# A change to a kernel

A Trainium2 kernel in Tile. Each change is traced through the code before it is run; then its result is given, and at the end why.

## The inputs

From the reference program:

~~~python
D_MODEL = 2048
BATCH = 1
SEQ = 512
DEPTH = 1
DEC_BATCH = 8
DEC_SEQ = 8
PAST_LEN = 2048
PAGE_SIZE = 128
N_HEADS = 32
N_KV_HEADS = 8
HEAD_DIM = 64
Q_PER_KV = N_HEADS // N_KV_HEADS
ATTN_WIDTH = N_HEADS * HEAD_DIM
KV_WIDTH = N_KV_HEADS * HEAD_DIM
WINDOW = 128
SSM_EXPAND = 2
SSM_WIDTH = SSM_EXPAND * D_MODEL
SSM_HEAD_DIM = 64
SSM_HEADS = SSM_WIDTH // SSM_HEAD_DIM
SSM_GROUPS = 8
HEADS_PER_GROUP = SSM_HEADS // SSM_GROUPS
D_STATE = 128
CONV_W = 4
CONV_DIM = SSM_WIDTH + 2 * SSM_GROUPS * D_STATE
SSD_CHUNK = 128
NORM_EPS = 1e-6
IN_SIZES = (ATTN_WIDTH, KV_WIDTH, KV_WIDTH, ATTN_WIDTH, CONV_DIM, SSM_WIDTH, SSM_HEADS, D_MODEL, D_MODEL)
IN_DIM = sum(IN_SIZES)
kernel_name = "hybrid_swa_sink_alibi_mamba2_gated_merge_step"
_drawn_inputs = setup_inputs
def setup_inputs(seed: int = 0) -> dict:
    key = jax.random.key(seed)
    ks = jax.random.split(key, 20)
    f32 = jnp.float32
    nrm = lambda k, shape, s=1.0: jax.random.normal(k, shape, f32) * s
    dt0 = jnp.exp(jax.random.uniform(ks[10], (DEPTH, SSM_HEADS), f32, math.log(1e-3), math.log(1e-1)))
    return {
        "x_prompt": nrm(ks[0], (BATCH, SEQ, D_MODEL)),
        "x_sample": nrm(ks[1], (DEC_BATCH, DEC_SEQ, D_MODEL)),
        "cache_k": nrm(ks[2], (DEPTH, DEC_BATCH, WINDOW, N_KV_HEADS, HEAD_DIM)),
        "cache_v": nrm(ks[3], (DEPTH, DEC_BATCH, WINDOW, N_KV_HEADS, HEAD_DIM)),
        "state_ssm": nrm(ks[4], (DEPTH, DEC_BATCH, SSM_HEADS, SSM_HEAD_DIM, D_STATE), 0.5),
        "state_conv": nrm(ks[5], (DEPTH, DEC_BATCH, CONV_W - 1, CONV_DIM)),
        "norm_pre": 1.0 + nrm(ks[6], (DEPTH, D_MODEL), 0.05),
        "w_in": nrm(ks[7], (DEPTH, D_MODEL, IN_DIM), D_MODEL ** -0.5),
        "conv_w": nrm(ks[8], (DEPTH, CONV_W, CONV_DIM), CONV_W ** -0.5),
        "conv_b": nrm(ks[9], (DEPTH, CONV_DIM), 0.05),
        "dt_bias": dt0 + jnp.log(-jnp.expm1(-dt0)),
        "a_log": jnp.log(jax.random.uniform(ks[11], (DEPTH, SSM_HEADS), f32, 1.0, 16.0)),
        "d_skip": 1.0 + nrm(ks[12], (DEPTH, SSM_HEADS), 0.1),
        "ssm_norm": 1.0 + nrm(ks[13], (DEPTH, SSM_WIDTH), 0.05),
        "attn_sinks": nrm(ks[14], (DEPTH, N_HEADS), 0.5),
        "w_attn_br": nrm(ks[15], (DEPTH, ATTN_WIDTH, D_MODEL), ATTN_WIDTH ** -0.5),
        "w_ssm_br": nrm(ks[16], (DEPTH, SSM_WIDTH, D_MODEL), SSM_WIDTH ** -0.5),
        "w_out": nrm(ks[17], (DEPTH, D_MODEL, D_MODEL), D_MODEL ** -0.5),
        "norm_post": 1.0 + nrm(ks[18], (DEPTH, D_MODEL), 0.05),
    }
def setup_inputs(seed=0):
    import zlib
    import numpy as np
    out = dict(_drawn_inputs(seed))
    spreads = {}
    factors = {'attn_sinks': 5.843}
    for name, (base, spread) in spreads.items():
        noise = np.random.default_rng([zlib.crc32(name.encode()), seed]).standard_normal(out[name].shape)
        drawn = base * np.exp(spread * noise) if base else spread * noise
        out[name] = __import__('jax').numpy.asarray(drawn.astype(out[name].dtype))
    for name, factor in factors.items():
        out[name] = (out[name] * factor).astype(out[name].dtype)
    return out
~~~

## The kernel

This version passes the check below. Parts that the changes do not touch are left out, as marked.

~~~python
from collections import deque
from contextlib import ExitStack
import numpy as np
import concourse.bacc as bacc
import concourse.bass as bass
import concourse.tile as tile
from concourse import mybir
from concourse.bass_utils import run_bass_kernel_spmd
F32 = mybir.dt.float32
F32R = mybir.dt.float32r
AF = mybir.ActivationFunctionType
ALU = mybir.AluOpType
PSUM = bass.MemoryType.PSUM
DRAM = bass.MemoryType.DRAM
P = 128
D = 2048
KC = 16
TP = 512
TS = 64
T = TP + TS
TH = T // 2
NB = 8
HD = 64
NKV = 8
GQ = 4
NH = 32
SH = 64
SG = 8
NCONV = 48
UK = 8
EPS = 1e-6
FAR = 1e30
Z_A, Z_S, G_A, G_S, KK, VV, QQ, XBC = 0, 16, 48, 64, 80, 84, 88, 104
N_IN = 152
SLOPES = [float(np.exp2(np.float32(-8.0 * (h + 1) / NH))) for h in range(NH)]
C_ID, C_TRI, C_BDT, C_BDO, C_BM, C_II = 0, 128, 256, 320, 384, 388
C_END = 516
A_DP, A_DS, A_SL = 0, 256, 800
A_END = 808
P_NPRE, P_SN, P_NPOST, P_DS = 0, 16, 48, 64
P_DTB, P_AL, P_SK, P_SKR = 96, 160, 224, 256
P_END = 264
def constants():
    c = np.zeros((P, C_END), np.float32)
    c[:, C_ID : C_ID + P] = np.eye(P)
    i = np.arange(P)
    c[:, C_TRI : C_TRI + P] = i[:, None] <= i[None, :]
    t = np.arange(TS)
    same = (t[:, None] // 8) == (t[None, :] // 8)
    c[:TS, C_BDT : C_BDT + TS] = same & (t[:, None] <= t[None, :])
    c[:TS, C_BDO : C_BDO + TS] = same
    r = np.arange(96)
    c[:96, C_BM : C_BM + 4] = ((r[:, None] % 32) // 8) == np.arange(4)[None, :]
    c[:, C_II : C_II + P] = (i[:, None] % TS) == (i[None, :] % TS)
    a = np.zeros((P, A_END), np.float32)
    d = i[:, None] + P - np.arange(2 * P)[None, :]
    a[:, A_DP : A_DP + 2 * P] = np.where((d >= 0) & (d < P), d, FAR)
    b_r, g_r, q_r = i // 32, (i // 8) % 4, i % 8
    kb, ks = np.arange(512) // P, np.arange(512) % P
    d1 = q_r[:, None] + P - ks[None, :]
    d1 = np.where((kb[None, :] == b_r[:, None]) & (d1 < P), d1, FAR)
    nb, ns = np.arange(32) // 8, np.arange(32) % 8
    d2 = q_r[:, None] - ns[None, :]
    d2 = np.where((nb[None, :] == b_r[:, None]) & (d2 >= 0), d2, FAR)
    a[:, A_DS : A_DS + 544] = np.concatenate([d1, d2], axis=1)
    for j in range(NKV):
        a[:, A_SL + j] = [-SLOPES[GQ * j + g] for g in g_r]
    return c, a
def rr(gens):
    gens = list(gens)
    while gens:
        for g in list(gens):
            try:
                next(g)
            except StopIteration:
                gens.remove(g)
                continue
            yield
class Prog:
    def __init__(self, tc, io):
        self.tc, self.nc, self.io = tc, tc.nc, io
        self.bg = deque()
        self.rate = 0.0
        self.credit = 0.0
        self.n = 0
        self.plan, self.tiles, self.di, self.si, self.ui = [], {}, 0, 0, 0
    def nm(self, s):
        self.n += 1
        return f"{s}_{self.n}"
    def t(self, pool, shape, tag, dt=F32, bufs=None):
        kw = {} if bufs is None else {"bufs": bufs}
        return pool.tile(list(shape), dt, tag=tag, name=self.nm(tag), **kw)
    def ps(self):
        return self.t(self.pp, (P, 512), "pb", bufs=4)
    def ld(self, out, src):
        self.nc.sync.dma_start(out, src)
    def st(self, dst, src):
        self.nc.sync.dma_start(dst, src)
    def pump(self):
        self.credit += self.rate
        while self.credit >= 1.0 and self.bg:
            self.credit -= 1.0
            self.step()
    def step(self):
        try:
            next(self.bg[0])
        except StopIteration:
            self.bg.popleft()
    def drain(self):
        while self.bg:
            self.step()
        self.credit = 0.0
    def w_dma(self, upto):
        while self.di < min(upto + 1, len(self.plan)):
            raw = self.t(self.wp, (P, UK * P), "wr", bufs=3)
            self.ld(raw, self.plan[self.di])
            self.tiles[self.di] = raw
            self.di += 1
    def w_split(self, upto):
        nc = self.nc
        while self.si < min(upto + 1, len(self.plan)):
            self.w_dma(self.si)
            raw = self.tiles[self.si]
            wh = self.t(self.wp, (P, UK * P), "wh", F32R, bufs=2)
            wl = self.t(self.wp, (P, UK * P), "wl", F32R, bufs=2)
            nc.scalar.copy(wh, raw)
            nc.vector.tensor_sub(wl, raw, wh.bitcast(F32))
            self.tiles[self.si] = (wh, wl)
            self.si += 1
    def dense(self, evac, m=P):
        nc = self.nc
        ps = self.t(self.pp, (P, 2, 512), "pd", bufs=2)
        k = 0
        while k < KC:
            u = self.ui
            self.ui += 1
            self.w_split(u)
            self.w_dma(u + 2)
            wh, wl = self.tiles.pop(u)
            for kk in range(UK * P // m):
                a = wh[:, kk * m : kk * m + m]
                b = wl[:, kk * m : kk * m + m]
                first, last = k == 0, k == KC - 1
                for wt, xt, s in ((a, self.XH, 0), (a, self.XL, 1), (b, self.XH, 2)):
                    for h in range(2):
                        nc.tensor.matmul(
                            ps[0:m, h, :TH],
                            wt,
                            xt[k][:, h * TH : h * TH + TH],
                            start=first and s == 0,
                            stop=last and s == 2,
                        )
                k += 1
                if kk == 1:
                    self.w_split(u + 1)
                    self.w_dma(u + 3)
                self.pump()
        evac(ps[0:m, :, :TH])
    def operand(self, k, src, scale=None):
        nc = self.nc
        xh = self.t(self.xp, (P, T), f"xh{k}", F32R)
        xl = self.t(self.xp, (P, T), f"xl{k}", F32R)
        if scale is None:
            nc.scalar.copy(xh, src)
            nc.vector.tensor_sub(xl, src, xh.bitcast(F32))
        else:
            nc.scalar.activation(xh, src, AF.Identity, scale=scale)
            nc.vector.scalar_tensor_tensor(xl, src, scale, xh.bitcast(F32), ALU.mult, ALU.subtract)
        self.XH[k], self.XL[k] = xh, xl
    def rstd(self, pool, sq, n, dst):
        nc = self.nc
        ss = self.ps()
        for i in range(4):
            nc.tensor.matmul(ss[:, i : i + 1], sq[:, i * P : i * P + P], self.one, start=True, stop=True)
        nc.tensor.matmul(ss[0:TS, 4:5], sq[:, TP:T], self.one, start=True, stop=True)
        r = self.t(pool, (P, 5), "rs_v", bufs=2)
        nc.vector.memset(r, 1.0)
        nc.vector.tensor_scalar(r[:, 0:4], ss[:, 0:4], 1.0 / n, EPS, ALU.mult, ALU.add)
        nc.vector.tensor_scalar(r[0:TS, 4:5], ss[0:TS, 4:5], 1.0 / n, EPS, ALU.mult, ALU.add)
        rp = self.t(pool, (P, 5), "rs_p", bufs=2)
        nc.gpsimd.tensor_tensor(rp, r, self.mhalf[:, 0:5], ALU.pow)
        b1 = self.ps()
        for i in range(4):
            nc.tensor.matmul(
                b1[:, i * P : i * P + P], rp[:, i : i + 1].broadcast_to([P, P]), self.ident, start=True, stop=True
            )
        b2 = self.ps()
        nc.tensor.matmul(
            b2[:, 0:TS], rp[0:TS, 4:5].broadcast_to([TS, P]), self.ident[0:TS, 0:TS], start=True, stop=True
        )
        nc.scalar.copy(dst[:, 0:TP], b1)
        nc.scalar.copy(dst[:, TP:T], b2[:, 0:TS])
    def run(self):
        nc, io, tc = self.nc, self.io, self.tc
        win = lambda c: [io["win"][2 * c], io["win"][2 * c + 1]]
        pl = self.plan
        for c in range(2):
            pl += win(Z_A + c)
        pl.append(io["wdt"])
        for c in list(range(Z_A + 2, Z_A + 16)) + list(range(Z_S, Z_S + 32)) + list(range(XBC, XBC + NCONV)):
            pl += win(c)
        for jj in range(4):
            for c in [KK + jj, VV + jj] + [QQ + 4 * jj + i for i in range(4)]:
                pl += win(c)
        for c in list(range(G_A, G_A + 16)) + list(range(G_S, G_S + 16)):
            pl += win(c)
        pl += [io["wat"][i] for i in range(32)]
        pl += [io["wss"][i] for i in range(64)]
        pl += [io["wo"][i] for i in range(32)]
        with ExitStack() as es:
            self.cp = es.enter_context(tc.tile_pool(name="cp", bufs=1))
            self.wp = es.enter_context(tc.tile_pool(name="wp", bufs=2))
            self.xp = es.enter_context(tc.tile_pool(name="xp", bufs=1))
            self.rp = es.enter_context(tc.tile_pool(name="rp", bufs=2))
            self.pp = es.enter_context(tc.tile_pool(name="pp", bufs=2, space=PSUM))
            self.dp = es.enter_context(tc.tile_pool(name="dp", bufs=1, space=DRAM))
            self.XH, self.XL = [None] * KC, [None] * KC
            cst = self.t(self.cp, (P, C_END), "cst")
            self.par = self.t(self.cp, (P, P_END), "par")
            self.ld(self.par, io["par"])
            self.ident = cst[:, C_ID : C_ID + P]
            self.tri = cst[:, C_TRI : C_TRI + P]
            self.bdt = cst[0:TS, C_BDT : C_BDT + TS]
            self.bdo = cst[0:TS, C_BDO : C_BDO + TS]
            self.bm = cst[0:96, C_BM : C_BM + 4]
            self.ii = cst[:, C_II : C_II + P]
            self.one = self.t(self.cp, (P, 1), "one")
            nc.vector.memset(self.one, 1.0)
            self.mhalf = self.t(self.cp, (P, 9), "mhalf")
            nc.vector.memset(self.mhalf, -0.5)
            self.RS = self.t(self.cp, (P, T), "RS")
            self.RSv = self.RS.rearrange("p (a b) -> p a b", a=2)
            dt = lambda n, s: self.dp.tile(list(s), F32, tag=n, name=n)
            self.d_za = dt("dza", (16, P, T))
            self.d_a = dt("da", (16, P, T))
            self.d_zs = [dt(f"dzs{i}", (P, T)) for i in range(32)]
            self.d_ga = [dt(f"dga{i}", (P, T)) for i in range(16)]
            self.d_gs = [dt(f"dgs{i}", (P, T)) for i in range(16)]
            self.d_xc = [dt(f"dxc{i}", (P, T)) for i in range(NCONV)]
            self.d_so = [dt(f"dso{i}", (P, T)) for i in range(32)]
            self.d_rs = [dt(f"drs{i}", (2, T)) for i in range(SG)]
            self.d_at = dt("dat", (SH, T))
            with ExitStack() as s2:
                self.setup(s2, cst)
                self.stage2(s2)
            with ExitStack() as s3:
                self.stage3(s3)
            with ExitStack() as s4:
                self.stage4(s4)
            with ExitStack() as s5:
                self.stage5(s5)
    def setup(self, s2, cst):
        nc, io = self.nc, self.io
        p2 = s2.enter_context(self.tc.tile_pool(name="p2", bufs=2))
        self.p2 = p2
        xs = []
        for k in range(KC):
            xr = self.t(p2, (P, T), "xr", bufs=KC)
            self.ld(xr, io["xT"][:, k])
            xs.append(xr)
            if k == 0:
                self.w_dma(0)
            if k == 7:
                self.w_dma(1)
            if k == 11:
                self.ld(cst, io["cst"])
        accs = [None, None]
        for k in range(KC):
            self.operand(k, xs[k], self.par[:, P_NPRE + k : P_NPRE + k + 1])
            if k == 0:
                self.w_split(0)
            if k == 7:
                self.w_split(1)
        for k in range(KC):
            h = k % 2
            if k < 2:
                accs[h] = self.t(p2, (P, T), f"acc{h}", bufs=1)
                nc.scalar.activation(accs[h], xs[k], AF.Square)
            else:
                nc.scalar.activation(xs[k], xs[k], AF.Square)
                (nc.vector if h else nc.gpsimd).tensor_add(accs[h], accs[h], xs[k])
        nc.vector.tensor_add(accs[0], accs[0], accs[1])
        self.acc0 = accs[0]
    def rs_evac(self, ps, dst):
        m = ps.shape[0]
        self.nc.vector.tensor_tensor(dst.rearrange("p (a b) -> p a b", a=2), ps, self.RSv[0:m], ALU.mult)
    def dt_evac(self, pd):
        nc, p, par = self.nc, self.p2, self.par
        raw = self.t(p, (SH, T), "att", bufs=1)
        self.rs_evac(pd, raw)
        tr = self.ps()
        for i in range(5):
            m = P if i < 4 else TS
            nc.tensor.transpose(tr[0:m, i * SH : i * SH + SH], raw[:, i * P : i * P + m], self.ident[0:SH, 0:SH])
        x = self.t(p, (P, 5, SH), "dx", bufs=1)
        nc.vector.memset(x, 0.0)
        for i in range(5):
            m = P if i < 4 else TS
            nc.vector.tensor_add(x[0:m, i], tr[0:m, i * SH : i * SH + SH], par[0:m, P_DTB : P_DTB + SH])
        e = self.t(p, (P, 5, SH), "de", bufs=1)
        nc.vector.scalar_tensor_tensor(e, x, -1.0, x, ALU.mult, ALU.max)
        nc.scalar.activation(e, e, AF.Exp, scale=-1.0)
        d = self.t(p, (P, 5, SH), "dd", bufs=1)
        nc.vector.tensor_scalar(d, e, 2.0, None, ALU.add)
        nc.vector.reciprocal(d, d)
        z = e
        nc.vector.tensor_mul(z, e, d)
        z2 = d
        nc.vector.tensor_mul(z2, z, z)
        q = self.t(p, (P, 5, SH), "dq", bufs=1)
        nc.vector.tensor_scalar(q, z2, 1.0 / 17, None, ALU.mult)
        for c in (15, 13, 11, 9, 7, 5, 3):
            nc.vector.scalar_tensor_tensor(q, q, 1.0 / c, z2, ALU.add, ALU.mult)
        nc.vector.scalar_tensor_tensor(q, q, 1.0, z, ALU.add, ALU.mult)
        nc.vector.tensor_scalar(x, x, 0.0, None, ALU.max)
        self.dt = self.t(self.cp, (P, 5, SH), "dt")
        nc.vector.scalar_tensor_tensor(self.dt, q, 2.0, x, ALU.mult, ALU.add)
# ... lines 318 to 324 left out
    def dt_tail(self):
        nc, p, adt = self.nc, self.p2, self.adt
        cum, last = self.ps(), self.ps()
        a4 = adt[:, 0:4].rearrange("p c h -> p (c h)")
# ... lines 329 to 372 left out
    def stage2(self, s2):
        nc, io, p = self.nc, self.io, self.p2
        par = self.par
        cpar = self.t(p, (P, 5 * NCONV), "cpar", bufs=1)
        scv = self.t(p, (P, NCONV * 24), "scv", bufs=1)
        cvo = self.t(p, (P, NCONV, 27), "cvo", bufs=1)
        L = 3 + TP + 11 * NB
        n = L - 3
        def silu_to(dst):
            def f(ps):
                raw = self.t(self.rp, (P, T), "raw", bufs=2)
                self.rs_evac(ps, raw)
                nc.scalar.activation(raw, raw, AF.Silu)
                self.st(dst, raw)
            return f
        def conv_to(m):
            def f(ps):
                s = self.t(p, (P, L), "cs", bufs=3)
                nc.gpsimd.memset(s[:, 0:3], 0.0)
                sv = s[:, 3 + TP : L].rearrange("p (b w) -> p b w", b=NB)
                nc.gpsimd.tensor_copy(
                    sv[:, :, 0:3], scv[:, m * 24 : m * 24 + 24].rearrange("p (b w) -> p b w", b=NB)
                )
                nc.vector.tensor_mul(s[:, 3 : 3 + TH], ps[:, 0], self.RS[:, 0:TH])
                nc.vector.tensor_mul(s[:, 3 + TH : 3 + TP], ps[:, 1, 0 : TP - TH], self.RS[:, TH:TP])
                nc.vector.tensor_mul(
                    sv[:, :, 3:11],
                    ps[:, 1, TP - TH : TH].rearrange("p (b w) -> p b w", b=NB),
                    self.RS[:, TP:T].rearrange("p (b w) -> p b w", b=NB),
                )
                nc.gpsimd.tensor_copy(cvo[:, m, 0:3], s[:, TP : TP + 3])
                nc.gpsimd.tensor_copy(cvo[:, m, 3:27].rearrange("p (b w) -> p b w", b=NB), sv[:, :, 8:11])
                acc = self.t(p, (P, n), "cacc", bufs=2)
                cw = lambda w: cpar[:, 4 * m + w : 4 * m + w + 1]
                nc.scalar.activation(acc, s[:, 0:n], AF.Identity, bias=cpar[:, 4 * NCONV + m : 4 * NCONV + m + 1], scale=cw(0))
                for w in range(1, 4):
                    nc.vector.scalar_tensor_tensor(acc, s[:, w : w + n], cw(w), acc, ALU.mult, ALU.add)
                o = self.t(p, (P, T), "co", bufs=2)
                nc.scalar.activation(o[:, 0:TP], acc[:, 0:TP], AF.Silu)
                av = acc[:, TP : TP + 11 * NB].rearrange("p (b w) -> p b w", b=NB)[:, :, 3:11]
                nc.scalar.activation(o[:, TP:T].rearrange("p (b w) -> p b w", b=NB), av, AF.Silu)
                self.st(self.d_xc[m], o)
            return f
        first = silu_to(self.d_za[0])
        def f0(ps):
            self.rstd(self.cp, self.acc0, float(D), self.RS)
            first(ps)
        self.dense(f0)
        self.dense(silu_to(self.d_za[1]))
        self.dense(self.dt_evac, m=SH)
        self.ld(scv, io["scv"])
        self.ld(cpar, io["cpar"])
        self.rate = 0.2
        for c in range(2, 16):
            if c == 3:
                self.bg.append(self.dt_tail())
            self.dense(silu_to(self.d_za[c]))
        self.drain()
        self.rate = 0.0
        for c in range(32):
            self.dense(silu_to(self.d_zs[c]))
        for m in range(NCONV):
            self.dense(conv_to(m))
        self.st(io["o_cv"], cvo)
    def stage3(self, s3):
        nc, io = self.nc, self.io
        p = self.p3 = s3.enter_context(self.tc.tile_pool(name="p3", bufs=2))
        self.ac = self.t(p, (P, A_END), "ac", bufs=1)
        self.ld(self.ac, io["acst"])
        for i, (src, dst) in enumerate((("ck_nat", "o_ksc"), ("cv_nat", "o_vsc"))):
            for b in range(NB):
                self.st(io[dst][b], io[src][b, 8:])
        self.rate = 0.72
        KV = {}
        QJ = {}
        def k_evac(jj):
# ... lines 449 to 462 left out
        def v_evac(jj):
            def f(ps):
                raw = self.t(self.rp, (P, T), "raw", bufs=2)
                self.rs_evac(ps, raw)
                self.st(io["o_v"][jj], raw[:, 384:T])
                self.vraw = raw
            return f
# ... lines 470 to 506 left out
        def master():
            prev = None
            for j in range(NKV):
                while ready[0] <= j:
                    yield
                bias = self.t(p, (P, GQ, 2 * P), "bias", bufs=1)
                for g in range(GQ):
                    nc.gpsimd.tensor_scalar(
                        bias[:, g], self.ac[:, A_DP : A_DP + 2 * P], -SLOPES[GQ * j + g], 1.0, ALU.mult, ALU.mult
                    )
                bs = self.t(p, (P, 544), "bs", bufs=1)
                nc.gpsimd.tensor_scalar(
                    bs, self.ac[:, A_DS : A_DS + 544], self.ac[:, A_SL + j : A_SL + j + 1], 1.0, ALU.mult, ALU.mult
                )
                for i in range(6):
                    st = {}
                    if i < 4:
                        f, b = self.a_front(j, i, bias, KV[j], QJ[j], st), self.a_back(j, i, KV[j], st)
                    else:
                        f, b = self.s_front(j, i - 4, bs, KV[j], QJ[j], st), self.s_back(j, i - 4, KV[j], st)
                    yield from rr([f] if prev is None else [f, prev])
                    prev = b
            yield from prev
        self.bg.append(master())
        for jj in range(4):
            self.dense(k_evac(jj))
            self.dense(v_evac(jj))
            for h in range(2):
                j = 2 * jj + h
                for c in range(2):
                    self.dense(q_evac(j, c))
                    if h == 0 and c == 0:
                        v_tail(jj)
                ready[0] = j + 1
        for c in range(2):
            self.dense(self.g_evac(self.d_ga[c]))
        self.drain()
    def g_evac(self, dst):
        def f(ps):
            raw = self.t(self.rp, (P, T), "raw", bufs=2)
            self.rs_evac(ps, raw)
            self.st(dst, raw)
        return f
    def za_load(self, j, c0, n, st):
        za = self.t(self.p3, (64, GQ, P), "za", bufs=3)
        src = self.d_za[2 * j : 2 * j + 2].rearrange("c (h p) t -> p (c h) t", p=64)
        self.ld(za[:, :, 0:n], src[:, :, c0 : c0 + n])
        st["za"] = za
    def za_store(self, j, c0, n, st):
        dst = self.d_a[2 * j : 2 * j + 2].rearrange("c (h p) t -> p (c h) t", p=64)
        self.st(dst[:, :, c0 : c0 + n], st["za"][:, :, 0:n])
    def a_front(self, j, i, bias, kv, q, st):
        nc, p = self.nc, self.p3
        KH, KL = kv[0], kv[1]
        sk = self.par[:, P_SK + GQ * j : P_SK + GQ * j + GQ]
        nk = P if i == 0 else 2 * P
        k0 = max(0, (i - 1) * P)
        sm = self.t(p, (P, 4, GQ), "sm4", bufs=3)
        S = st["S"] = self.t(p, (P, GQ, 2 * P), "s", bufs=2)
        for pr in range(2):
# ... lines 567 to 584 left out
            if pr == 0:
                yield
        nc.vector.tensor_scalar(sm[:, 1], sm[:, 0], -1.0, None, ALU.mult)
        nc.vector.tensor_add(sm[:, 2], sk, sm[:, 1])
        for g in range(GQ):
# ... lines 590 to 596 left out
        for g in range(GQ):
            s = S[:, g, 0:nk]
            nc.gpsimd.tensor_scalar(s, s, sm[:, 2, g : g + 1], 1.0, ALU.mult, ALU.mult)
        yield
    def a_back(self, j, i, kv, st):
        nc, p = self.nc, self.p3
        vh, vl = kv[2], kv[3]
        vs = slice(64 * (j % 2), 64 * (j % 2) + 64)
        kb = 1 if i == 0 else 2
        b0 = max(0, i - 1)
        S = st["S"]
        pt = []
        for b in range(kb):
# ... lines 610 to 612 left out
            ph = self.t(p, (P, 512), "ph", F32R, bufs=2)
            pl = self.t(p, (P, 512), "pl", F32R, bufs=2)
            nc.scalar.copy(ph, tp)
            nc.vector.tensor_sub(pl, tp, ph.bitcast(F32))
            pt.append((ph, pl))
            yield
        po = self.ps()
        for b in range(kb):
            ph, pl = pt[b]
            h, l = vh[:, b0 + b, vs], vl[:, b0 + b, vs]
            nc.tensor.matmul(po[0:64], h, ph, start=b == 0, stop=False)
            nc.tensor.matmul(po[0:64], l, ph, start=False, stop=False)
            nc.tensor.matmul(po[0:64], h, pl, start=False, stop=b == kb - 1)
        za = st["za"]
        nc.vector.tensor_mul(za, po[0:64].rearrange("p (g n) -> p g n", g=GQ), za)
        self.za_store(j, i * P, P, st)
        yield
    def s_front(self, j, u, bs, kv, q, st):
        nc, io, p = self.nc, self.io, self.p3
        KH, KL = kv[0], kv[1]
# ... lines 633 to 642 left out
        ns = slice(TP + 32 * u, TP + 32 * u + 32)
        nc.gpsimd.tensor_copy(ch[:, TP:544], KH[:, ns])
        nc.gpsimd.tensor_copy(cl[:, TP:544], KL[:, ns])
        yield
        s = st["S"] = self.t(p, (P, 544), "ss", bufs=1)
# ... lines 648 to 650 left out
        for x in range(2):
# ... lines 652 to 655 left out
            nc.vector.tensor_tensor_reduce(
                s[:, c], ps[:, 0:272], bs[:, c], 1.0, m[:, 0:1] if x else skr, ALU.add, ALU.max, m[:, x : x + 1]
            )
        nc.vector.tensor_scalar(m[:, 2:3], m[:, 1:2], -1.0, None, ALU.mult)
        nc.scalar.activation(s, s, AF.Exp, bias=m[:, 2:3], accum_out=m[:, 3:4])
        nc.scalar.activation(m[:, 4:5], skr, AF.Exp, bias=m[:, 2:3])
        yield
        nc.vector.tensor_add(m[:, 5:6], m[:, 3:4], m[:, 4:5])
        nc.vector.reciprocal(m[:, 6:7], m[:, 5:6])
        nc.gpsimd.tensor_scalar(s, s, m[:, 6:7], 1.0, ALU.mult, ALU.mult)
        yield
    def s_back(self, j, u, kv, st):
# ... lines 668 to 678 left out
        yield
        yield
        po = self.ps()
        for b in range(4):
            nc.tensor.matmul(po[0:64, 0:P], cv[:, b], pt[:, b * P : b * P + P], start=b == 0, stop=False)
        nc.tensor.matmul(po[0:64, 0:P], vn[:, u, vs], pn, start=False, stop=True)
        zv = za[:, :, 0:32].rearrange("p g (b w) -> p g b w", b=4)
        pv = po[0:64, 0:P].rearrange("p (b g w) -> p g b w", b=4, g=GQ)
        nc.vector.tensor_mul(zv, pv, zv)
        self.za_store(j, TP + 32 * u, 32, st)
        yield
    def stage4(self, s4):
        self.p4 = s4.enter_context(self.tc.tile_pool(name="p4", bufs=2))
        self.cm = self.t(self.p4, (P, NB * 136), "cm", F32R, bufs=1)
        self.nc.gpsimd.memset(self.cm.bitcast(F32), 0.0)
        def prompt(g):
            prev = None
            for c in range(4):
                st = {}
                f, b = self.d_front(g, c, st), self.d_back(g, c, st)
                yield from rr([f] if prev is None else [f, prev])
                prev = b
            yield from prev
        def sample(g):
            st = {}
            yield from self.e_front(g, st)
            yield from self.e_back(g, st)
            yield from self.d_norm(g)
        def master():
            self.G = {}
            self.group_load(0)
            yield
            yield from prompt(0)
            for g in range(1, SG):
                self.group_load(g)
                yield from rr([sample(g - 1), prompt(g)])
            yield from sample(SG - 1)
        self.bg.append(master())
        self.rate = 1.0
        for c in range(2, 16):
            self.dense(self.g_evac(self.d_ga[c]))
        for c in range(16):
            self.dense(self.g_evac(self.d_gs[c]))
        self.drain()
    def group_load(self, g):
        p = self.p4
        xs = [self.t(p, (P, T), "xs", bufs=8) for _ in range(4)]
        B = self.t(p, (P, T), "B", bufs=2)
        C = self.t(p, (P, T), "C", bufs=2)
        self.ld(B, self.d_xc[32 + g])
        self.ld(C, self.d_xc[40 + g])
        for f in range(4):
            self.ld(xs[f], self.d_xc[4 * g + f])
        self.G[g] = {"xs": xs, "B": B, "C": C, "S": None}
    def hb(self, ap, m=P):
        return ap.unsqueeze(2).broadcast_to([m, 8, HD])
    def d_front(self, g, c, st):
        nc, p, G = self.nc, self.p4, self.G[g]
        xs, B, C = G["xs"], G["B"], G["C"]
        bl = slice(c * P, c * P + P)
        h8 = slice(8 * g, 8 * g + 8)
        at = st["at"] = self.t(p, (P, 8, P), "att", bufs=2)
        self.ld(at, self.d_at[h8, bl].unsqueeze(0).broadcast_to([P, 8, P]))
        ps = self.ps()
        for f in range(4):
            nc.tensor.transpose(ps[:, f * P : f * P + P], xs[f][:, bl], self.ident)
        xdt = st["xdt"] = self.t(p, (P, 8, HD), "xdt", bufs=2)
        nc.vector.tensor_tensor(xdt, ps.rearrange("p (h d) -> p h d", h=8), self.hb(self.dt[:, c, h8]), ALU.mult)
        xde = st["xde"] = self.t(p, (P, 8, HD), "xde", bufs=2)
        nc.gpsimd.tensor_tensor(xde, xdt, self.hb(self.dec[:, c, h8]), ALU.mult)
        for f in range(4):
            dc = self.par[:, P_DS + 4 * g + f : P_DS + 4 * g + f + 1]
            nc.scalar.activation(xs[f][:, bl], xs[f][:, bl], AF.Identity, scale=dc)
        yield
        cb = self.ps()
# ... lines 754 to 758 left out
        nc.scalar.copy(bt, cb[:, P : 2 * P])
        nc.gpsimd.tensor_tensor(at, self.at[:, c, h8].unsqueeze(2).broadcast_to([P, 8, P]), at, ALU.subtract)
        nc.scalar.activation(at, at, AF.Relu)
        nc.scalar.activation(at, at, AF.Exp, scale=-1.0)
# ... lines 763 to 771 left out
    def d_back(self, g, c, st):
        nc, p, G = self.nc, self.p4, self.G[g]
        xs, C = G["xs"], G["C"]
        bl = slice(c * P, c * P + P)
        at, xdt, xde, bt = st["at"], st["xdt"], st["xde"], st["bt"]
        if c > 0:
# ... lines 778 to 784 left out
            for f in range(4):
                nc.gpsimd.tensor_add(xs[f][:, bl], xs[f][:, bl], e2[:, f])
            yield
        pst = self.ps()
        nc.tensor.matmul(pst, bt, xde.rearrange("p h d -> p (h d)"), start=True, stop=True)
        if c == 0:
            S2 = G["S"] = self.t(p, (P, TP), "S", bufs=1)
            nc.scalar.copy(S2, pst)
        else:
            S2 = G["S"]
            sv = S2.rearrange("p (h d) -> p h d", h=8)
            nc.gpsimd.tensor_tensor(
                sv,
                sv,
# ... lines 799 to 809 left out
        for f in range(4):
            nc.vector.tensor_add(xs[f][:, bl], yi[:, f * P : f * P + P], xs[f][:, bl])
        if c == 3:
            self.st(self.io["o_sp"][g], S2)
        yield
    def e_front(self, g, st):
        nc, p, G = self.nc, self.p4, self.G[g]
        xs, B, C = G["xs"], G["B"], G["C"]
        sc = slice(TP, T)
        h8 = slice(8 * g, 8 * g + 8)
        ats = st["ats"] = self.t(p, (TS, 8, TS), "ats", bufs=1)
        self.ld(ats, self.d_at[h8, sc].unsqueeze(0).broadcast_to([TS, 8, TS]))
        ps = self.ps()
        for f in range(4):
            nc.tensor.transpose(ps[0:TS, f * P : f * P + P], xs[f][:, sc], self.ident)
        xdts = st["xdts"] = self.t(p, (TS, 8, HD), "xdts", bufs=1)
        nc.vector.tensor_tensor(
            xdts, ps[0:TS].rearrange("p (h d) -> p h d", h=8), self.hb(self.dt[0:TS, 4, h8], TS), ALU.mult
        )
        xde = st["xdes"] = self.t(p, (TS, 8, HD), "xdes", bufs=1)
        nc.gpsimd.tensor_tensor(xde, xdts, self.hb(self.dec[0:TS, 4, h8], TS), ALU.mult)
        for f in range(4):
            dc = self.par[:, P_DS + 4 * g + f : P_DS + 4 * g + f + 1]
            nc.scalar.activation(xs[f][:, sc], xs[f][:, sc], AF.Identity, scale=dc)
        cmv = self.cm.rearrange("p (b w) -> p b w", b=NB)
        cv = C[:, sc].rearrange("p (b w) -> p b w", b=NB)
        nc.scalar.copy(cmv[:, :, 0:8], cv)
        nc.vector.tensor_sub(cmv[:, :, 64:72], cv, cmv[:, :, 0:8].bitcast(F32))
        yield
        cb = self.ps()
        nc.tensor.matmul(cb[0:TS, 0:TS], B[:, sc], C[:, sc], start=True, stop=True)
        nc.tensor.transpose(cb[0:TS, P : 2 * P], B[:, sc], self.ident)
        cbm = self.t(p, (P, P), "cbm", bufs=3)
        nc.vector.tensor_mul(cbm[0:TS, 0:TS], cb[0:TS, 0:TS], self.bdt)
        bts = st["bts"] = self.t(p, (TS, P), "bts", bufs=1)
        nc.scalar.copy(bts, cb[0:TS, P : 2 * P])
        nc.gpsimd.tensor_tensor(
            ats, self.at[0:TS, 4, h8].unsqueeze(2).broadcast_to([TS, 8, TS]), ats, ALU.subtract
        )
        nc.scalar.activation(ats, ats, AF.Relu)
        nc.scalar.activation(ats, ats, AF.Exp, scale=-1.0)
        yield
        nc.vector.tensor_tensor(ats, ats, cbm[0:TS, 0:TS].unsqueeze(1).broadcast_to([TS, 8, TS]), ALU.mult)
        yield
    def e_stack(self, u, st):
        nc, p = self.nc, self.p4
        us = slice(32 * u, 32 * u + 32)
        xdf = st["xdes"].rearrange("p h d -> p (h d)")
        bts = st["bts"]
        x3 = self.t(p, (96, TP), "x3", F32R, bufs=1)
        nc.scalar.copy(x3[0:32], xdf[us])
        nc.scalar.copy(x3[32:64], xdf[us])
        nc.vector.tensor_sub(x3[64:96], xdf[us], x3[us].bitcast(F32))
        b3 = self.t(p, (96, P), "b3", F32R, bufs=1)
        other = slice(32 - 32 * u, 64 - 32 * u)
        nc.scalar.copy(b3[us], bts[us])
        nc.scalar.copy(b3[64:96], bts[us])
        nc.vector.tensor_sub(b3[other], bts[us], b3[us].bitcast(F32))
        bm = self.t(p, (96, 4, P), "bm", F32R, bufs=1)
        nc.vector.tensor_tensor(
            bm,
            b3.bitcast(F32).unsqueeze(1).broadcast_to([96, 4, P]),
            self.bm.unsqueeze(2).broadcast_to([96, 4, P]),
            ALU.mult,
        )
        return x3, bm
    def e_back(self, g, st):
        nc, io, p, G = self.nc, self.io, self.p4, self.G[g]
        xs, C = G["xs"], G["C"]
        h8 = slice(8 * g, 8 * g + 8)
        ats, xdts = st["ats"], st["xdts"]
        S0, SHL = {}, {}
        def load(b):
            s0 = S0[b] = self.t(p, (P, TP), "s0", bufs=3)
            self.ld(s0, io["sst"][g, :, b])
        def split(b):
            h = self.t(p, (P, TP), "sh", F32R, bufs=2)
            l = self.t(p, (P, TP), "sl", F32R, bufs=1)
            nc.scalar.copy(h, S0[b])
            nc.vector.tensor_sub(l, S0[b], h.bitcast(F32))
            SHL[b] = h, l
        load(0)
        load(1)
        x3, bm = self.e_stack(0, st)
        split(0)
        yield
        yp = self.ps()
        for b in range(NB):
            if b == 4:
                x3, bm = self.e_stack(1, st)
            if b + 1 < NB:
                split(b + 1)
            h, l = SHL.pop(b)
            cm = self.cm[:, b * P : b * P + P]
            nc.tensor.matmul(yp, cm, h, start=b == 0, stop=False)
            nc.tensor.matmul(yp, cm, l, start=False, stop=b == NB - 1)
            ps = self.ps()
            nc.tensor.matmul(ps, bm[:, b % 4], x3, start=True, stop=True)
            s0v = S0[b].rearrange("p (h d) -> p h d", h=8)
            nc.gpsimd.tensor_tensor(s0v, s0v, self.hb(self.es[:, b, h8]), ALU.mult)
            nc.vector.tensor_add(S0[b], S0[b], ps)
            self.st(io["o_ss"][g, :, b], S0[b])
            if b + 2 < NB:
                load(b + 2)
            yield
        yi = self.ps()
        for h in range(8):
            nc.tensor.matmul(yi[0:TS, h * HD : h * HD + HD], ats[:, h], xdts[:, h], start=True, stop=True)
        y2f = self.t(p, (P, 4, P), "y2", bufs=1).rearrange("p f n -> p (f n)")
        y2 = y2f.rearrange("p (h d) -> p h d", h=8)
        nc.vector.tensor_tensor(y2, yp.rearrange("p (h d) -> p h d", h=8), self.hb(self.eat[:, h8]), ALU.mult)
        nc.vector.tensor_add(y2f[0:TS], yi[0:TS], y2f[0:TS])
        z = G["z"] = []
        for f in range(2):
            t = self.t(p, (P, T), "z", bufs=2)
            self.ld(t, self.d_zs[4 * g + f])
            z.append(t)
        yield
        yt = self.ps()
        for f in range(4):
            nc.tensor.matmul(yt[:, f * P : f * P + P], y2f[:, f * P : f * P + P], self.ii, start=True, stop=True)
        for f in range(4):
            xd = xs[f][:, TP:T]
            nc.vector.tensor_add(xd, yt[:, f * P : f * P + TS], xd)
        yield
    def d_norm(self, g):
        nc, p, G = self.nc, self.p4, self.G[g]
        xs, z = G["xs"], G["z"]
        acc = None
        for f in range(4):
            nc.vector.tensor_mul(xs[f], xs[f], z[f])
            if f + 2 < 4:
                t = self.t(p, (P, T), "z", bufs=2)
                self.ld(t, self.d_zs[4 * g + f + 2])
                z.append(t)
            sq = self.t(p, (P, T), "gsq", bufs=2)
            nc.scalar.activation(sq, xs[f], AF.Square)
            if acc is None:
                acc = sq
            else:
                nc.gpsimd.tensor_add(acc, acc, sq)
            yield
        yield
        yield
        ss = [self.ps(), self.ps()]
        s1 = self.t(p, (1, T), "s1", bufs=1)
        for h in range(2):
            nc.tensor.matmul(
                ss[h][0:1, 0:TH], self.one, acc[:, h * TH : h * TH + TH], start=True, stop=True
            )
            nc.scalar.copy(s1[:, h * TH : h * TH + TH], ss[h][0:1, 0:TH])
        d = self.d_rs[g]
        self.st(d[0:1], s1)
        r = self.t(p, (TS, 9), "rs_v", bufs=1)
        self.ld(r, d[0].rearrange("(p c) -> p c", p=TS))
        nc.vector.tensor_scalar(r, r, 1.0 / 512, EPS, ALU.mult, ALU.add)
        nc.gpsimd.tensor_tensor(r, r, self.mhalf[0:TS], ALU.pow)
        self.st(d[1].rearrange("(p c) -> p c", p=TS), r)
        rs = self.t(p, (P, T), "gsq", bufs=2)
        self.ld(rs, d[1:2].broadcast_to([P, T]))
        for _ in range(4):
            yield
        for f in range(4):
            gc = self.par[:, P_SN + 4 * g + f : P_SN + 4 * g + f + 1]
            nc.vector.scalar_tensor_tensor(xs[f], xs[f], gc, rs, ALU.mult, ALU.mult)
            self.st(self.d_so[4 * g + f], xs[f])
            yield
    def stage5(self, s5):
        nc, io = self.nc, self.io
        p = s5.enter_context(self.tc.tile_pool(name="p5", bufs=1))
        par = self.par
        v2 = lambda t: t.rearrange("p (a b) -> p a b", a=2)
        M = [None] * KC
        def load_ops(src):
            for k in range(KC):
                r = self.t(p, (P, T), "or", bufs=3)
                self.ld(r, src(k))
                self.operand(k, r)
        def gate(src, n):
            sg = self.t(p, (P, T), "sg", bufs=3)
            self.ld(sg, src[n])
            nc.scalar.activation(sg, sg, AF.Sigmoid)
            return sg
        def a_evac(n):
            sg = gate(self.d_ga, n)
            def f(ps):
                M[n] = self.t(p, (P, T), f"m{n}")
                nc.vector.tensor_mul(v2(M[n]), ps, v2(sg))
            return f
        def s_evac(n):
            sg = gate(self.d_gs, n)
            def f(ps):
                nc.vector.tensor_mul(v2(sg), ps, v2(sg))
                nc.gpsimd.tensor_add(M[n], M[n], sg)
            return f
        load_ops(lambda k: self.d_a[k])
        for n in range(KC):
            self.dense(a_evac(n))
        for half in range(2):
            load_ops(lambda k: self.d_so[16 * half + k])
            for n in range(KC):
                self.dense(s_evac(n))
        for k in range(KC):
            self.operand(k, M[k])
        acc = self.t(p, (P, T), "oacc")
        O = [None] * KC
        def o_evac(n):
            def f(ps):
                O[n] = self.t(p, (P, T), f"m{n}")
                nc.scalar.activation(v2(O[n]), ps, AF.Identity, scale=par[:, P_NPOST + n : P_NPOST + n + 1])
                if n == 0:
                    nc.scalar.activation(v2(acc), ps, AF.Square)
                else:
                    sq = self.t(p, (P, T), "osq", bufs=2)
                    nc.scalar.activation(v2(sq), ps, AF.Square)
                    nc.gpsimd.tensor_add(acc, acc, sq)
            return f
        X = []
        for n in range(KC):
            self.dense(o_evac(n))
            if 2 <= n < 12:
                x = self.t(p, (P, T), "xres", bufs=10)
                self.ld(x, io["xT"][:, n - 2])
                X.append(x)
        for n in range(10, KC):
            x = self.t(p, (P, T), "xres", bufs=10)
            self.ld(x, io["xT"][:, n])
            X.append(x)
        self.rstd(self.cp, acc, float(D), self.RS)
        for n in range(KC):
            nc.vector.tensor_mul(O[n], O[n], self.RS)
            (nc.gpsimd if n % 3 == 1 else nc.vector).tensor_add(O[n], O[n], X[n])
            self.st(io["o_y"][:, n], O[n])
_OUT = {
    "o_y": (P, KC, T),
    "o_k": (4, P, 192),
    "o_v": (4, P, 192),
    "o_cv": (P, NCONV, 27),
    "o_ksc": (NB, 120, 512),
    "o_vsc": (NB, 120, 512),
    "o_sp": (SG, P, TP),
    "o_ss": (SG, P, NB, TP),
}
def _tiles(w):
    k, n = w.shape
    return w.reshape(k // (UK * P), UK, P, n // P, P).transpose(3, 0, 2, 1, 4).reshape(-1, P, UK * P)
def _lay(i):
    f = {k: np.asarray(v) for k, v in i.items()}
# ... lines 1058 to 1061 left out
    a = {}
    a["win"] = np.concatenate([_tiles(t) for t in (za, zs, ga, gs, k, v, q, xbc)], axis=0)
    a["wdt"] = np.ascontiguousarray(dt.reshape(KC, P, SH).transpose(1, 0, 2)).reshape(P, KC * SH)
    a["wat"] = _tiles(f["w_attn_br"][0])
# ... lines 1066 to 1102 left out
def build(arrays):
    nc = bacc.Bacc("TRN2", target_bir_lowering=False, num_devices=1)
    io = {
        n: nc.dram_tensor(n, v.shape, mybir.dt.from_np(v.dtype), kind="ExternalInput").ap() for n, v in arrays.items()
    }
    for n, s in _OUT.items():
        io[n] = nc.dram_tensor(n, s, F32, kind="ExternalOutput").ap()
    with tile.TileContext(nc) as tc:
        Prog(tc, io).run()
    return nc
# ... lines 1113 to 1133 left out
~~~

## The check

Each version is built for the chip and then run in the instruction-level simulator with its race detector on. The run must end, and the outputs must be finite and agree with the reference within bounds. A version can fail by a data race, a semaphore race, a deadlock, NaN or inf, wrong values, a read of memory that it has not written, or a refusal by the build. The simulator fills memory that was never written with NaN and refuses most reads of bytes that still belong to an earlier tile. Tile gives a tile its slot at its first write; tiles of one tag take their slots in the order in which the code first writes them, while other ready work may be reordered; a deadlock over slots is found when the kernel is built.

## Change 1, to the kernel above

~~~diff
--- before.py
+++ after.py
@@ -156,6 +156,30 @@
                     self.w_dma(u + 3)
                 self.pump()
         evac(ps[0:m, :, :TH])
+    def dense2(self, ev0, ev1):
+        nc = self.nc
+        pss = [self.t(self.pp, (P, 2, 512), "pd", bufs=2) for _ in range(2)]
+        for half in range(2):
+            u = self.ui
+            self.ui += 2
+            self.w_split(u + 1)
+            self.w_dma(u + 3)
+            w = [self.tiles.pop(u), self.tiles.pop(u + 1)]
+            for kk in range(UK):
+                k = half * UK + kk
+                for c in range(2):
+                    a, b = w[c][0][:, kk * P : kk * P + P], w[c][1][:, kk * P : kk * P + P]
+                    for wt, xt, s in ((a, self.XH, 0), (a, self.XL, 1), (b, self.XH, 2)):
+                        for h in range(2):
+                            nc.tensor.matmul(
+                                pss[c][:, h, :TH],
+                                wt,
+                                xt[k][:, h * TH : h * TH + TH],
+                                start=k == 0 and s == 0,
+                                stop=k == KC - 1 and s == 2,
+                            )
+        ev0(pss[0][:, :, :TH])
+        ev1(pss[1][:, :, :TH])
     def operand(self, k, src, scale=None):
         nc = self.nc
         xh = self.t(self.xp, (P, T), f"xh{k}", F32R)
@@ -194,8 +218,7 @@
         nc, io, tc = self.nc, self.io, self.tc
         win = lambda c: [io["win"][2 * c], io["win"][2 * c + 1]]
         pl = self.plan
-        for c in range(2):
-            pl += win(Z_A + c)
+        pl += [io["win"][2 * (Z_A + c) + u] for u in range(2) for c in range(2)]
         pl.append(io["wdt"])
         for c in list(range(Z_A + 2, Z_A + 16)) + list(range(Z_S, Z_S + 32)) + list(range(XBC, XBC + NCONV)):
             pl += win(c)
@@ -260,27 +283,31 @@
             xs.append(xr)
             if k == 0:
                 self.w_dma(0)
-            if k == 7:
+            if k == 1:
                 self.w_dma(1)
             if k == 11:
                 self.ld(cst, io["cst"])
-        accs = [None, None]
         for k in range(KC):
             self.operand(k, xs[k], self.par[:, P_NPRE + k : P_NPRE + k + 1])
             if k == 0:
                 self.w_split(0)
-            if k == 7:
+            if k == 1:
                 self.w_split(1)
+        acc = {}
         for k in range(KC):
-            h = k % 2
+            e = nc.gpsimd if k in (0, 2, 4, 6) else nc.vector
             if k < 2:
-                accs[h] = self.t(p2, (P, T), f"acc{h}", bufs=1)
-                nc.scalar.activation(accs[h], xs[k], AF.Square)
+                a = acc[e] = self.t(p2, (P, T), f"acc{k}", bufs=1)
             else:
-                nc.scalar.activation(xs[k], xs[k], AF.Square)
-                (nc.vector if h else nc.gpsimd).tensor_add(accs[h], accs[h], xs[k])
-        nc.vector.tensor_add(accs[0], accs[0], accs[1])
-        self.acc0 = accs[0]
+                a = xs[k]
+            if e is nc.gpsimd:
+                e.tensor_mul(a, xs[k], xs[k])
+            else:
+                nc.scalar.activation(a, xs[k], AF.Square)
+            if k >= 2:
+                e.tensor_add(acc[e], acc[e], a)
+        self.acc0 = acc[nc.vector]
+        nc.vector.tensor_add(self.acc0, self.acc0, acc[nc.gpsimd])
     def rs_evac(self, ps, dst):
         m = ps.shape[0]
         self.nc.vector.tensor_tensor(dst.rearrange("p (a b) -> p a b", a=2), ps, self.RSv[0:m], ALU.mult)
@@ -417,8 +444,7 @@
         def f0(ps):
             self.rstd(self.cp, self.acc0, float(D), self.RS)
             first(ps)
-        self.dense(f0)
-        self.dense(silu_to(self.d_za[1]))
+        self.dense2(f0, silu_to(self.d_za[1]))
         self.dense(self.dt_evac, m=SH)
         self.ld(scv, io["scv"])
         self.ld(cpar, io["cpar"])
@@ -703,16 +729,19 @@
             st = {}
             yield from self.e_front(g, st)
             yield from self.e_back(g, st)
-            yield from self.d_norm(g)
+        def tail(g):
+            if g >= 0:
+                yield from self.d_norm(g)
+            if g + 2 < SG:
+                self.group_load(g + 2)
+            yield
         def master():
             self.G = {}
             self.group_load(0)
             yield
-            yield from prompt(0)
-            for g in range(1, SG):
-                self.group_load(g)
-                yield from rr([sample(g - 1), prompt(g)])
-            yield from sample(SG - 1)
+            for g in range(SG):
+                yield from rr([prompt(g), sample(g), tail(g - 1)])
+            yield from tail(SG - 1)
         self.bg.append(master())
         self.rate = 1.0
         for c in range(2, 16):
@@ -880,11 +909,11 @@
         ats, xdts = st["ats"], st["xdts"]
         S0, SHL = {}, {}
         def load(b):
-            s0 = S0[b] = self.t(p, (P, TP), "s0", bufs=3)
+            s0 = S0[b] = self.t(p, (P, TP), "s0", bufs=2)
             self.ld(s0, io["sst"][g, :, b])
         def split(b):
             h = self.t(p, (P, TP), "sh", F32R, bufs=2)
-            l = self.t(p, (P, TP), "sl", F32R, bufs=1)
+            l = self.t(p, (P, TP), "sl", F32R, bufs=2)
             nc.scalar.copy(h, S0[b])
             nc.vector.tensor_sub(l, S0[b], h.bitcast(F32))
             SHL[b] = h, l
~~~

### Trace

1. The diff, hunk by hunk.
- `dense2`: two "pd" PSUM tiles, four plan entries in two halves, weights via "wr", "wh", "wl".
- Plan: the first four entries are reordered.
- `setup`: `w_dma(1)` and `w_split(1)` move to k == 1. The square sum uses tags "acc0" and "acc1" with another engine split, and `self.acc0` becomes the vector-side tile.
- `stage2`: `dense2(f0, silu_to(self.d_za[1]))` replaces two `dense` calls.
- `stage4`: sample(g) now runs beside prompt(g). `tail(g - 1)` holds `d_norm` and `group_load`.
- `e_back`: "s0" goes from 3 to 2 slots, "sl" from 1 to 2.

2. Plan order. `[io["win"][2 * (Z_A + c) + u] for u in range(2) for c in range(2)]` with Z_A = 0 gives win 0, 2, 1, 3. Entry 4 is `wdt`, as before. In `dense2`, half 0 pops tiles 0 and 1, which are column 0 and column 1 for k 0..7. Half 1 pops 2 and 3, the same columns for k 8..15. `k = half * UK + kk` matches: kk = 0 of half 1 uses XH[8] with the first block of win 1. Afterwards ui is 4, so `dense(self.dt_evac, m=SH)` takes `wdt`. The mapping is right.

3. Weight slots. Setup issues raw 0 and raw 1 and splits both, so si = 2. In half 0, `w_split(1)` does nothing and `w_dma(3)` writes raw 2 (third "wr" slot) and raw 3 (slot of raw 0). Raw 0 was last read by split 0, earlier in the code. In half 1, `w_split(3)` writes wh 2 and wh 3 into the slots of wh 0 and wh 1, whose last readers are half 0's matmuls, already written in the code. `w_dma(5)` takes the slots of raw 1 and raw 2, both split by then. Does any writer need a slot whose last reader comes later? None does. The next `dense` has u = 4, and `w_split(4)` waits only on half 1's matmuls.

4. PSUM in `dense2`. "pd" tiles are (P, 2, 512) fp32, two banks each. Two of them plus four "pb" banks is eight, as before. The groups (c, h) are interleaved, each in its own 2 KiB bank, with N = 288. The Trainium skill's PSUM page says that a starting matmul clears the written bits of its whole bank. Could one group clear another's bits? `start=k == 0 and s == 0` occurs once per (c, h), and the four banks differ. Each bank takes 16 × 3 matmuls with stop on the last. No bits are lost.

5. Evacuation. `ev0` runs `rstd`, which writes RS using "pb" tiles, then `first(ps)`. `ev1` reads RS afterwards. The slice `pss[0][:, :, :TH]` is [128, 2, 288], so `self.RSv[0:m]` has m = 128. The third "pd" tile (for dt) waits for `ev0`, and `ev0` needs nothing from the dt matmuls. `pump` is absent, but rate is 0.0 and `bg` is empty there.

6. Square sum. k = 0: gpsimd `tensor_mul(a, xs[0], xs[0])` into acc0. k = 1: ScalarE Square into acc1. k = 2: in place in xs[2], then added to acc0. k = 3: ScalarE, vector add to acc1. k = 8 to 15 all go to the vector side. The gpsimd side holds 0, 2, 4, 6; the vector side holds the other twelve: sixteen in all. Is any accumulator added before its first write? `if k >= 2` excludes k = 0 and 1, which write the whole of each tile. All operands are fp32 SBUF tiles, which gpsimd may access. The in-place squares follow every `operand` read of xs in code, so the tracked write-after-read order covers them. The final add merges acc0 into acc1, and `self.acc0` names acc1. The dictionary needs the same engine object on each access; nothing printed contradicts that.

7. Earlier `w_split(1)` in setup: it needs raw 1, issued at k == 1 of the load loop, into its own slot. Closed by `w_dma(1)`.

8. Stage 4 schedule by hand. `group_load(0)`, then g = 0: prompt(0), sample(0), tail(-1). `if g >= 0` skips the norm, and 1 < 8 loads group 1. g = 1: prompt(1), sample(1), tail(0) runs `d_norm(0)` and loads group 2. g = 6: tail(5) loads 7. g = 7: tail(6) norms 6 and loads nothing. Then tail(7) norms 7. Every group is loaded before `rr` reaches it, since `rr` finishes tail(g - 1), which loads g + 1. Every norm follows both prompt and sample of its group.

9. "xs" slots: 8. Groups 0 and 1 fill them. Group 2 needs group 0's four, last read by `self.st(self.d_so[4 * g + f], xs[f])` in `d_norm(0)`, which stands before `group_load(2)`. "B" and "C" have two slots; group 2 takes group 0's, last used in rr(0). Both are free in code order.

10. prompt(g) and sample(g) on the same xs tiles: prompt touches `bl`, columns 0..511, and sample touches `TP:T`. They are disjoint columns. Could the prompt scale apply twice to sample columns? `e_front` transposes and scales `[:, sc]` only, `d_front` `[:, bl]` only. No bytes are shared.

11. "z" has two slots, and sample(g) now overlaps `d_norm(g-1)`. `d_norm` reads z0 and writes z2 on its first turn, z1 and z3 on its second, and reads z2 and z3 on turns 3 and 4. `e_back(g)` writes its z tiles after three `e_front` yields, one before the loop and eight in it: turn 13. Is the order of first writes safe? Turns 2 and 4 come before 13, so the old tiles have all their readers earlier. "gsq", "s1" and "rs_v" belong to `d_norm` alone, and successive tails do not overlap.

12. "s0" with two slots. load(0), load(1), split(0). b = 0: split(1) reads S0[1]; S0[0] is scaled, added and stored; `load(2)` then takes slot 0. b = 3: split(4) reads S0[4]; S0[3] is stored; load(5) takes its slot. b = 7: no load. The next sample's load(0) and load(1) take the slots of S0[6] and S0[7], both stored. "sl" has two: split(b+1) writes while l of b awaits its matmul, two live. "s0" drops 2048 bytes per partition and "sl" gains 2048, so the space is unchanged.

13. `self.cm` is one tile. `e_front(g)` writes its 0:8 and 64:72 columns; `e_back(g)` reads it on turns 5..12. sample(g+1) starts only after rr(g) ends. x3, bm, ats, bts and xdts likewise belong to one sample at a time.

14. "pb" has four slots. `yp` lives from turn 5 to 13, plus one `ps` per b. The tail asks for two at turn 7, and each is copied at once. The printed d_front and d_back read theirs soon; lines 754 to 809 are partly left out. Can a cycle form? `yp` finishes from h, l and cm, whose loads wait only for earlier "s0" stores. The ps adds behind those stores stand earlier in the code.

15. "y2" has one slot and is read in the turn after its write; prompt's turn 14 falls between. If the left-out e2 shared that tag, its write would wait for the yt matmuls. Those need only y2f, `self.ii` and a "pb" slot; yp and yi are already consumed, so a slot is free. The later read can be scheduled first, and that wait closes no cycle.

16. Weighing: no fault was found. The riskiest new access is the z load of `e_back(g)` beside `d_norm(g-1)`, closed by the `d_norm` reads on turns 3 and 4 against turn 13. The two-slot "s0" is closed by `load(b + 2)` standing after the store. What remains open is the left-out prompt code and its tag use. The forecast is a pass.

Verdict before the run: it passes the check (chance of passing: 83 in 100).

### Result

The version passed the check.

## Why change 1 passed

A near version was refused by the build:

~~~text
ValueError: Not enough space for pool "p4" with 92.0625 kb per partition, max_allocated=0 in MemoryType.SB. There was 90.8125 kb per partition left
  Pool allocated at kernel.py:691
  line 1118, in kernel: nc = build(a)
  line 1114, in build: Prog(tc, io).run()
  line 210, in run: with ExitStack() as es:
~~~

From that version to this one (the hunks that bear on the fault; 4 others are left out):

~~~diff
--- before.py
+++ after.py
@@ -884,5 +910,5 @@
         S0, SHL = {}, {}
         def load(b):
-            s0 = S0[b] = self.t(p, (P, TP), "s0", bufs=3)
+            s0 = S0[b] = self.t(p, (P, TP), "s0", bufs=2)
             self.ld(s0, io["sst"][g, :, b])
         def split(b):
~~~

The likeliest place to break was the size of pool "p4". Change 1 raises "sl" from 1 to 2 slots so that `split(b + 1)` can run ahead, and each slot of (P, TP) at 4 bytes costs 512 × 4 = 2048 bytes per partition. `self.t(p, (P, TP), "s0", bufs=2)` gives the same 2048 bytes back.

The near version already has the two-slot "sl" but keeps "s0" at 3. Its message asks for 92.0625 kb with 90.8125 kb left, 1.25 kb too many. One "s0" slot less makes 90.0625 kb, which fits with 0.75 kb to spare. That is also the total of the kernel before the change, which had "s0" at 3 and "sl" at 1. The other hunks add no tile to p4.

Two "s0" slots are enough because `load(b + 2)` stands after `self.st(io["o_ss"][g, :, b], S0[b])`, so the slot it takes has all its readers earlier in the code. The rule is the builder's, from the message: a pool's tags times their slots must fit in the space left.

On a chip. No chip run of this version is shown, and a pass in the simulator leaves that open.

The trace in hindsight. Step 12 decided it: it offset the 2048 bytes and showed that the slots rotate.

Step 3, "waits only on half 1's matmuls": `w_split(4)` also reads raw 4, so it waits for that load too.

Step 14, "whose loads wait only for earlier "s0" stores": h and l are split copies in two-slot tags, so they also wait for the matmuls of b - 2, and cm is copied from C. Neither slip makes a cycle.

Steps 14 and 15 lean on left-out prompt lines, and step 15 guesses e2's tag. The pass settles that the build finds no slot deadlock and the simulator no race there.

To carry over. When a change gives one tag of a nearly full SBUF pool another slot, add up the pool's bytes per partition and find the tag that pays for it. Then check that the shortened tag's next load stands after the last reader of the slot it reuses, or that this reader does not wait for that load or for work behind it.
